# A change to a kernel

A Trainium2 kernel in Tile. Each change is traced through the code before it is run; then its result is given, and at the end why.

## The inputs

From the reference program:

~~~python
D_MODEL = 1024
BATCH = 1
SEQ = 512
DEPTH = 2
DEC_BATCH = 8
DEC_SEQ = 1
PAST_LEN = 1024
PAGE_SIZE = 128
N_A_LAYERS = DEPTH // 2
N_B_LAYERS = DEPTH - N_A_LAYERS
D_PLE = 256
EPS = 1e-6
D_RNN = (5 * D_MODEL) // 4
N_RG_BLOCKS = 16
RG_BLOCK = D_RNN // N_RG_BLOCKS
RG_CONV_W = 4
RG_C = 8.0
D_FF = 3 * D_MODEL
FFN_CONV_W = 3
HEAD_DIM = 64
N_HEADS = D_MODEL // HEAD_DIM
N_KV_HEADS = 2
HPG = N_HEADS // N_KV_HEADS
L_CMP = 32
D_CMP = 16
CMP_HIDDEN = 2 * HEAD_DIM
L_SLC = 64
N_SEL = 16
WINDOW = 512
Q_BLOCK = 128
ROPE_THETA = 10000.0
NEG = -1e30
kernel_name = 'hawk_nsa_yoco_decoder_step'
~~~

The reference program's inputs, by name, type and shape:

~~~text
x_prompt: float32 [1, 512, 1024]
x_sample: float32 [8, 1, 1024]
p_prompt: float32 [2, 1, 512, 256]
p_sample: float32 [2, 8, 1, 256]
cache_cmp_kv: float32 [80, 128, 2, 2, 64]
cache_slc_kv: float32 [80, 128, 2, 2, 64]
cache_win_kv: float32 [8, 512, 2, 2, 64]
state_rg_conv: float32 [1, 8, 3, 1280]
state_rg_h: float32 [1, 8, 1280]
state_ffn_conv: float32 [2, 8, 2, 6144]
page_table: int32 [8, 8]
g_mix: float32 [2, 1024]
g_ffn: float32 [2, 1024]
g_ple: float32 [2, 1024]
g_final: float32 [1024]
rg_w_in: float32 [1, 1024, 2560]
rg_conv_w: float32 [1, 4, 1280]
rg_conv_b: float32 [1, 1280]
rg_w_a: float32 [1, 16, 80, 80]
rg_b_a: float32 [1, 16, 80]
rg_w_x: float32 [1, 16, 80, 80]
rg_b_x: float32 [1, 16, 80]
rg_lambda: float32 [1, 1280]
rg_w_out: float32 [1, 1280, 1024]
g_kv: float32 [1024]
w_kv: float32 [1024, 768]
cmp_pos: float32 [32, 2, 64]
cmp_w1: float32 [2, 2048, 128]
cmp_b1: float32 [2, 128]
cmp_w2: float32 [2, 128, 64]
attn_w_qg: float32 [1, 1024, 1072]
attn_w_o: float32 [1, 1024, 1024]
ffn_w_up: float32 [2, 1024, 6144]
ffn_conv_w: float32 [2, 3, 6144]
ffn_conv_b: float32 [2, 6144]
ffn_w_down: float32 [2, 3072, 1024]
ple_w_in: float32 [2, 256, 1024]
ple_w_gate: float32 [2, 1024, 1024]
~~~

## The kernel

This version passes the check below. Parts that the changes do not touch are left out, as marked.

~~~python
from contextlib import ExitStack
import numpy as np
import concourse.bass as bass
import concourse.tile as tile
from concourse import mybir
from concourse._compat import with_exitstack
F32 = mybir.dt.float32
F32R = mybir.dt.float32r
BF = mybir.dt.bfloat16
I32 = mybir.dt.int32
AF = mybir.ActivationFunctionType
OP = mybir.AluOpType
AX = mybir.AxisListType
# ... lines 14 to 27 left out
CID, CRM, CG, CMD, CMC = 0, 128, 256, 384, 512
CVAL, CMB, CBLK, CPM = 640, 644, 652, 666
CCOS, CSIN, CW = 667, 667 + NT, 667 + 2 * NT
def constants():
# ... lines 32 to 48 left out
    c[:, CMB:CMB + 8] = (p[:, None] // 16 == np.arange(8)[None, :])
# ... lines 50 to 94 left out
def kernel_body(ctx: ExitStack, tc: tile.TileContext, I, O):
    nc = tc.nc
    act, dve, pool, pe, sp = nc.scalar, nc.vector, nc.gpsimd, nc.tensor, nc.sync
    P = ctx.enter_context(tc.tile_pool(name="sb", bufs=1))
    scope = ctx.enter_context(ExitStack())
    PP = scope.enter_context(tc.tile_pool(name="ps", bufs=1, space=PSUM))
    pbuf = dict(mm=3, tr=2)
    def T(dt=F32):
        return P.tile([128, TC], dt, name="t", tag="t", bufs=T_BUFS)
    def W(dt=F32R):
        return P.tile([128, 1024], dt, name="w", tag="w", bufs=W_BUFS)
# ... lines 106 to 109 left out
    def TR():
        return PP.tile([128, 512], F32, name="tr", tag="tr", bufs=pbuf["tr"])
    def f32(ap):
        return ap.bitcast(F32)
    def k3(ap, a):
        return ap.rearrange("p (a b) -> p a b", a=a)
    def halves(ap):
        return ap.rearrange("p (h n) -> p h n", h=2)
    def split(src, hi, lo, hi_eng=None, lo_eng=None):
        if hi_eng is None or hi_eng is act:
            act.activation(hi, src, AF.Copy)
        else:
            hi_eng.tensor_copy(hi, src)
        (lo_eng or dve).tensor_sub(lo, src, f32(hi))
    def mm3(out, wh, wl, xh, xl, start, stop):
        pe.matmul(out, wh, xh, start=start, stop=False)
        pe.matmul(out, wh, xl, start=False, stop=False)
        pe.matmul(out, wl, xh, start=False, stop=stop)
    cst = P.tile([128, CCOS], F32, name="cst")
# ... lines 129 to 131 left out
    ident = cst[:, CID:CID + 128]
    def x_in():
        xp = I["x_prompt"][0]
        raws = [W(F32) for _ in range(4)] + [RAW()]
# ... lines 136 to 140 left out
        sp.dma_start(cst[:, 128:CCOS], I["consts"][:, 128:CCOS])
        for tb in range(5):
            rows = 128 if tb < 4 else NS
            for q in range(0, 8, 4):
                ps = TR()
                for a in range(4):
                    pe.transpose(ps[:, a * rows:(a + 1) * rows],
                                 raws[tb][:rows, (q + a) * 128:(q + a + 1) * 128], ident[:rows, :rows])
                eng = act.copy if q else dve.tensor_copy
                eng(x[:, q:q + 4, tb * 128:tb * 128 + rows], k3(ps[:, :4 * rows], 4))
    sp.dma_start(ident, I["consts"][:, 0:128])
    dve.memset(onesf, 1.0)
    voff = {n: sum(r for _, r in VECS[:q]) for q, (n, _) in enumerate(VECS)}
# ... lines 154 to 156 left out
    sml = P.tile([128, 64], F32, name="sml")
    rgs = P.tile([128, 2, 10], F32, name="rgs")
    def rg_scales():
        lam = vec[:, voff["rg_lambda"]:voff["rg_lambda"] + 10]
        z, a, b, c = (sml[:, 10 * q:10 * q + 10] for q in range(4))
        dve.tensor_scalar(a, lam, -1.0, None, op0=OP.mult)
        dve.tensor_tensor(b, a, lam, op=OP.min)
        act.activation(z, b, AF.Exp)
        dve.tensor_scalar(b, z, 2.0, None, op0=OP.add)
        dve.reciprocal(c, b)
        dve.tensor_mul(z, z, c)
        dve.tensor_mul(b, z, z)
        dve.tensor_scalar(c, b, 1.0 / 17, 1.0 / 15, op0=OP.mult, op1=OP.add)
        for q in (13, 11, 9, 7, 5, 3, 1):
            dve.tensor_mul(c, c, b)
            dve.tensor_scalar(c, c, 1.0 / q, None, op0=OP.add)
        dve.tensor_mul(c, c, z)
        dve.tensor_scalar(a, a, 0.0, None, op0=OP.max)
        dve.scalar_tensor_tensor(a, c, 2.0, a, op0=OP.mult, op1=OP.add)
        dve.tensor_scalar(rgs[:, 0, :], a, 4.0, None, op0=OP.mult)
        dve.tensor_scalar(rgs[:, 1, :], a, -8.0, None, op0=OP.mult)
    class Stream:
# ... lines 179 to 183 left out
        def add(self, load, cols, views):
# ... lines 185 to 188 left out
        def ahead(self, limit=None):
# ... lines 190 to 192 left out
            while self.nsplit < top and len(self.live) < W_BUFS // 2:
# ... lines 194 to 197 left out
                hi, lo = W(), W()
                h = hi[:, :k * m].rearrange("p (k m) -> p k m", k=k)
                l = lo[:, :k * m].rearrange("p (k m) -> p k m", k=k)
                split(src, h, l)
# ... lines 202 to 223 left out
    def add_cols(w, K, c0, n):
# ... lines 225 to 227 left out
        ws.add(load, K * 256, [
# ... lines 229 to 232 left out
    def add_pin(w):
# ... lines 234 to 236 left out
        ws.add(load, 2048, [
            (lambda raw, q=q: (k3(raw[:, :2048], 2)[:, :, q * 512:(q + 1) * 512], 2, 512)) for q in range(2)])
    def add_out10(w):
        wv = w.rearrange("(k p) n -> p k n", p=128)
        for n in range(8):
            def load(raw, n=n):
                sp.dma_start(k3(raw[:, :1280], 10), wv[:, :, n * 128:(n + 1) * 128])
            ws.add(load, 1280, [(lambda raw, q=q: (k3(raw[:, :1280], 10)[:, 5 * q:5 * q + 5, :], 5, 128))
                                for q in range(2)])
    def add_gates(m):
        n = 2 * len(gate_tiles(m))
        ws.add(lambda raw: sp.dma_start(raw[:, :n * 128], I["gates"][:, GOFF[m]:GOFF[m + 1]]), n * 128,
               [lambda raw: (k3(raw[:, :n * 128], n), n, 128)])
    def add_ffn(i):
        wu = I["ffn_w_up"][i].rearrange("(k p) (s n) -> p k s n", p=128, s=2)
        wd = I["ffn_w_down"][i]
        def up(j):
# ... lines 254 to 257 left out
            ws.add(load, 2048, [
# ... lines 259 to 278 left out
    def emit_k(ps, h, l, ki, xh, xl, first, last, m=128):
# ... lines 280 to 284 left out
    def dense(N, K, rhs, post, kouter=1, parts=1, m=128, n0=0, mid=None, at=None):
        n = n0
        while n < N:
            g = min(kouter if n == n0 else 1, N - n)
            us = [[ws.take() for _ in range(parts)] for _ in range(g)]
            pss = [MM() for _ in range(g)]
# ... lines 291 to 299 left out
            for a in range(g):
                for u, _ in us[a]:
# ... lines 302 to 305 left out
    class Norm:
        def __init__(self):
            self.acc, self.n = None, 0
        def add(self, xj):
            sq = T()
            act.activation(sq[:, :NT], xj, AF.Square)
            if self.acc is None:
                self.acc = sq
            else:
                (dve if self.n == 7 else pool).tensor_add(self.acc[:, :NT], self.acc[:, :NT], sq[:, :NT])
            self.n += 1
        def rstd(self):
            acc = self.acc[:, :NT]
            ps = TR()
# ... lines 320 to 325 left out
            dve.tensor_scalar(v, k3(ps[:, 0:10], 5)[:, :, 0], 1.0 / D, EPS, op0=OP.mult, op1=OP.add)
            dve.tensor_scalar(yi, v.bitcast(I32), -0.5, 1597463007.0, op0=OP.mult, op1=OP.add)
            dve.tensor_scalar(v2, v, -0.5, None, op0=OP.mult)
            yc = yi.bitcast(F32)
            for _ in range(3):
                dve.tensor_mul(t, yc, yc)
                dve.tensor_mul(t, t, v2)
                dve.scalar_tensor_tensor(y, t, 1.5, yc, op0=OP.add, op1=OP.mult)
                yc = y
            return y
        def bcast(self, y):
            r = T()
            ps = TR()
            for c in range(4):
                pe.transpose(ps[:, c * 128:(c + 1) * 128], y[:, c:c + 1].to_broadcast([128, 128]), ident)
            act.copy(r[:, 0:NP], ps)
            ps = TR()
            pe.transpose(ps[:, 0:128], y[:, 4:5].to_broadcast([128, 128]), ident)
            act.copy(r[:, NP:NT], ps[:, 120:128])
            return r
        def full(self):
            return self.bcast(self.rstd())
    def make_xg(xj, g):
        h, l = T(F32R), T(F32R)
        act.activation(h[:, :NT], xj, AF.Copy, scale=g)
        dve.scalar_tensor_tensor(l[:, :NT], xj, g, f32(h[:, :NT]), op0=OP.mult, op1=OP.subtract)
        return h, l
    def evac_scaled(dst, ps, r):
        with tc.high_priority():
            dve.tensor_mul(halves(dst), ps[:, :, 0:HN], halves(r[:, :NT]))
    rgo = [("g", m) for m in range(10)] + [("y", m) for m in range(10)]
    add_dense(I["rg_w_in"][0], 8, DR, 10)
    wy = I["rg_w_in"][0].rearrange("(k p) n -> p k n", p=128)
    for kind, m in rgo:
        if kind == "g":
            add_gates(m)
        else:
            def load(raw, m=m):
                sp.dma_start(k3(raw[:, :1024], 8), wy[:, :, m * 128:(m + 1) * 128])
            ws.add(load, 1024, [lambda raw: (k3(raw[:, :1024], 8), 8, 128)])
    add_out10(I["rg_w_out"][0])
    add_ffn(0)
    add_dense(I["ple_w_gate"][0], 8, 0, 8)
    add_dense(I["w_kv"], 8, 0, 6)
    ws.stop, ws.cstop = len(ws.units), len(ws.chunks)
    wg = I["attn_w_qg"][0].rearrange("(k p) n -> p k n", p=128)
    ws.add(lambda raw: sp.dma_start(k3(raw[:, :384], 8), wg[:, :, 1024:1072]), 384,
           [lambda raw: (k3(raw[:, :384], 8), 8, 48)])
    add_dense(I["attn_w_qg"][0], 8, 0, 8)
    stop_qg = len(ws.units), len(ws.chunks)
    add_dense(I["attn_w_o"][0], 8, 0, 8)
    add_ffn(1)
    add_dense(I["ple_w_gate"][1], 8, 0, 8)
    x_in()
    nm = Norm()
    xg = [make_xg(x[:, j, :], V("g_mix", j)) for j in range(8)]
    for j in range(8):
        nm.add(x[:, j, :])
    ws.ahead()
    rstd = nm.full()
    rg_t, rg_p, rg_o = T(), T(), T()
    sp.dma_start(rg_t[:, 0:320], I["rg_state"])
    hst = rg_t[:, 0:240].rearrange("p (k m b) -> p k m b", k=3, m=10)
    h0 = k3(rg_t[:, 240:320], 10)
    pre = k3(rg_p[:, 0:80], 10)
    tm2 = k3(rg_p[:, 80:160], 10)
    cw = vec[:, voff["rg_conv_w"]:voff["rg_conv_w"] + 40].rearrange("p (k m) -> p k m", k=4)
    for k in range(3):
        dst = pre if k == 0 else tm2
        pool.tensor_mul(dst, hst[:, k], cw[:, k, :].unsqueeze(2).to_broadcast([128, 10, 8]))
        if k:
            pool.tensor_add(pre, pre, tm2)
    sp.dma_start(O["rg_conv_sample"][0][:, 0:2, :], I["state_rg_conv"][0][:, 1:3, :])
    pti = P.tile([128, 8], I32, name="pti")
    ptf = P.tile([128, 8], F32, name="ptf")
    idx = P.tile([128, 8], I32, name="idx")
    ptab = I["page_table"]
    for q in range(8):
        sp.dma_start(pti[16 * q:16 * q + 16, :], bass.AP(tensor=ptab.tensor, offset=ptab.offset + q,
                                                        ap=[[0, 16], [8, 8], [1, 1]]))
    dve.tensor_copy(ptf, pti)
    dve.tensor_scalar(idx, ptf, 16.0, cst[:, CPM:CPM + 1], op0=OP.mult, op1=OP.add)
    def gather(cache, b):
        t = RAW()
        pool.indirect_dma_start(
            out=t, out_offset=None, in_=cache.rearrange("n (q r) j g d -> (n q) (r j g d)", r=8),
            in_offset=bass.IndirectOffsetOnAxis(ap=idx[:, b:b + 1], axis=0))
        return t.rearrange("p (r j c) -> p r j c", r=8, j=2)
    st_c = k3(rg_o[:, 0:110], 11)
    st_h = k3(rg_o[:, 110:200], 9)
    xcs = [None] * 10
    xq = []
    def post_xr(m, ps):
        xr, xc = T(), T()
        pool.memset(xr[:, 0:3], 0.0)
        evac_scaled(xr[:, 3:3 + NT], ps, rstd)
        act.activation(xc[:, :NT], xr[:, 3:3 + NT], AF.Identity, scale=V("rg_conv_w", 30 + m), bias=V("rg_conv_b", m))
# ... lines 423 to 426 left out
    def conv_xr():
        m, xr, xc = xq.pop(0)
        for d in (1, 2, 3):
            dve.scalar_tensor_tensor(xc[:, :NP], xr[:, 3 - d:3 - d + NP], V("rg_conv_w", (3 - d) * 10 + m),
                                     xc[:, :NP], op0=OP.mult, op1=OP.add)
        pool.tensor_add(xc[:, NP:NT], xc[:, NP:NT], pre[:, m, :])
        h, l = T(F32R), T(F32R)
        split(xc[:, :NT], h[:, :NT], l[:, :NT])
# ... lines 435 to 439 left out
    def gates(m):
# ... lines 441 to 443 left out
        pr, pi = MM(), MM()
        for gi, ps in enumerate((pr, pi)):
# ... lines 446 to 449 left out
        act.activation(halves(r[:, :NT]), pr[:, :, 0:HN], AF.Sigmoid, bias=V("rg_b_a", m))
        act.activation(halves(i[:, :NT]), pi[:, :, 0:HN], AF.Sigmoid, bias=V("rg_b_x", m))
# ... lines 452 to 456 left out
    def decay(m):
        r = rr[m][:, :NT]
        ae = aa[m] = T()
        act.activation(ae[:, :NT], r, AF.Exp, scale=rgs[:, 1, m:m + 1])
        act.activation(r, r, AF.Tanh, scale=rgs[:, 0, m:m + 1])
    def ratio(m):
        t, a = rr[m][:, :NT], aa[m][:, :NT]
        dve.scalar_tensor_tensor(a, a, 1.0, t, op0=OP.add, op1=OP.mult)
        dve.tensor_scalar(a, a, -1.0, 1.0, op0=OP.mult, op1=OP.add)
    def root(m):
        act.activation(rr[m][:, :NT], rr[m][:, :NT], AF.Sqrt)
    def drive(m):
        t, a, u = rr[m][:, :NT], aa[m][:, :NT], xi[m][:, :NT]
        dve.scalar_tensor_tensor(t, a, 1.0, t, op0=OP.add, op1=OP.mult)
        pool.memset(t[:, 0:1], 1.0)
        (dve if m % 3 == 2 else pool).tensor_mul(u, t, u)
    def scan(m):
        h, a, u = rr[m], aa.pop(m)[:, :NT], xi.pop(m)[:, :NT]
        dve.tensor_tensor_scan(h[:, :NP], a[:, :NP], u[:, :NP], 0.0, op0=OP.mult, op1=OP.add)
# ... lines 476 to 483 left out
    def out_split(m):
        h, l = T(F32R), T(F32R)
        split(zz.pop(m)[:, :NT], h[:, :NT], l[:, :NT])
        yh[m] = (h, l)
    def y_unit(m, mid):
        def post(_, ps):
            z = zz[m] = T()
            evac_scaled(z[:, :NT], ps, rstd)
# ... lines 492 to 497 left out
    def slot(i):
        for w in SLOTS[i].split():
# ... lines 500 to 512 left out
    def state_rows(stash, nr, dst):
        w = nr * 10
        ps = TR()
        tc.keep_in_program_order(pe.transpose(ps[:w, 0:128], stash.rearrange("p r m -> p (r m)"), ident))
# ... lines 517 to 522 left out
    def ple_load(i):
        t = [T() for _ in range(3)]
# ... lines 525 to 529 left out
    def ple_in(t):
        ph, pl = [T(F32R) for _ in range(2)], [T(F32R) for _ in range(2)]
        for a in range(2):
            for col, blocks in ((0, [(t[q // 2][:, (q % 2) * 256 + a * 128:(q % 2) * 256 + (a + 1) * 128], 128)
                                     for q in range(4)]),
                                (NP, [(t[2][:NS, a * 128:(a + 1) * 128], NS)])):
                ps = TR()
                n = 0
                for src, rows in blocks:
                    pe.transpose(ps[:, n:n + rows], src, ident[:rows, :rows])
                    n += rows
                split(ps[:, :n], ph[a][:, col:col + n], pl[a][:, col:col + n])
# ... lines 542 to 558 left out
    def into_x(gname, goff, nm, out):
        def post(n, ps):
            xn = x[:, n, :]
            dve.tensor_add(halves(xn), halves(xn), ps[:, :, 0:HN])
            if nm is not None:
                out.append(make_xg(xn, V(gname, goff + n)))
                nm.add(xn)
        return post
    def ffn_state(i):
        a, b = T(), T()
        for k, t in enumerate((a, b)):
# ... lines 570 to 572 left out
            pool.tensor_mul(v, v, w.unsqueeze(2).to_broadcast([128, 48, 8]))
# ... lines 574 to 577 left out
    def ffn(i, xg, rstd, pv, nm, xgn):
# ... lines 579 to 581 left out
        def half(j, ps):
            up, t = T(), T()
            pool.memset(up[:, 0:2], 0.0)
            evac_scaled(up[:, 2:2 + NT], ps, rstd)
            pool.tensor_copy(st[:, :, j], up[:, NP:NP + 10])
            act.activation(t[:, :NT], up[:, 2:2 + NT], AF.Identity, scale=V("ffn_conv_w", 144 * i + 96 + j), bias=V("ffn_conv_b", 48 * i + j))
            for d in (1, 2):
                dve.scalar_tensor_tensor(t[:, :NP], up[:, 2 - d:2 - d + NP], V("ffn_conv_w", 144 * i + (2 - d) * 48 + j),
                                         t[:, :NP], op0=OP.mult, op1=OP.add)
            pool.tensor_add(t[:, NP:NT], t[:, NP:NT], pv[:, j, :])
            return t
        def post(q, ps, j):
            tiles[q] = half(j + 24 * q, ps)
            if q:
# ... lines 596 to 599 left out
                split(a, h[:, :NT], l[:, :NT])
                hh[j] = (h, l)
        first = True
        for kind, v in ffn_order():
# ... lines 604 to 606 left out
            else:
                last = v == 2
                rhs = [hh.pop(8 * v + k) for k in range(8)]
                if last:
                    xg.clear()
# ... lines 612 to 614 left out
                if last:
                    pins.append(pin_units(ple_in(pl)))
                dense(8, 8, rhs, p, n0=4)
        return st
    def ffn_state_out(i, st):
        for q0, n in ((0, 4), (4, 1)):
            ps = TR()
            for q in range(n):
                pe.transpose(ps[:96, q * 128:(q + 1) * 128],
                             st.rearrange("p r t -> p (r t)")[:, (q0 + q) * 96:(q0 + q + 1) * 96], ident)
            t = T()
            act.copy(t[:96, :n * 128], ps[:96, :n * 128])
            for q in range(n):
                for e in range(2):
                    r = 2 * (q0 + q) + e
                    dst = O["ffn_conv_prompt"][i, 0, r] if r < 2 else O["ffn_conv_sample"][i, r - 2, 1]
                    sp.dma_start(dst.rearrange("(m p) -> m p", p=128),
                                 t[e * 48:(e + 1) * 48, q * 128:(q + 1) * 128])
    def ple(i, xg, rstd, pin, after):
        def post(n, ps):
            z = T()
            evac_scaled(z[:, :NT], ps, rstd)
            act.activation(z[:, :NT], z[:, :NT], AF.Sigmoid)
            (dve if n == 7 else pool).tensor_mul(z[:, :NT], z[:, :NT], pin[n][:, :NT])
            dve.tensor_add(x[:, n, :], x[:, n, :], z[:, :NT])
            after(n)
        dense(8, 8, xg, post, kouter=2)
    nm, xgn = Norm(), []
    pv = ffn_state(0)
    p = into_x("g_ffn", 0, nm, xgn)
    dense(4, 10, yh, p, parts=2, kouter=2)
    state_rows(st_c, 11, lambda r: rows10(O["rg_conv_prompt"][0, 0, r] if r < 3 else O["rg_conv_sample"][0, r - 3, 2]))
    state_rows(st_h, 9, lambda r: rows10(O["rg_h_prompt"][0, 0] if r < 1 else O["rg_h_sample"][0, r - 1]))
    rg_t = rg_p = rg_o = None
    dense(8, 10, yh, p, parts=2, n0=4)
    yh = None
    rstd = nm.full()
    nm, xgp = Norm(), []
    st = ffn(0, xgn, rstd, pv, nm, xgp)
    rstd = nm.full()
    ffn_state_out(0, st)
    nmk, xgk = Norm(), []
    def after0(n):
        xgk.append(make_xg(x[:, n, :], V("g_kv", n)))
        nmk.add(x[:, n, :])
    ple(0, xgp, rstd, pins.pop(), after0)
    xgp = None
    cosT, sinT = T(), T()
    sp.dma_start(cosT[:, :NT], I["consts"][:, CCOS:CCOS + NT])
    sp.dma_start(sinT[:, :NT], I["consts"][:, CSIN:CSIN + NT])
    rmat = cst[:, CRM:CRM + 128]
    ws.rawlimit = 1
    w1h = [[T(F32R) for _ in range(4)] for _ in range(2)]
    w1l = [[T(F32R) for _ in range(4)] for _ in range(2)]
    for j in range(2):
        raw = RAW()
        sp.dma_start(k3(raw, 16), I["cmp_w1"][j].rearrange("(k p) e -> p k e", p=128))
        for q in range(4):
            split(raw[:, q * 512:(q + 1) * 512], w1h[j][q][:, 0:512], w1l[j][q][:, 0:512])
    def w1(j, k):
        a = slice((k % 4) * 128, (k % 4 + 1) * 128)
        return w1h[j][k // 4][:, a], w1l[j][k // 4][:, a]
    w2r = T()
    sp.dma_start(k3(w2r[:, 0:128], 2), I["cmp_w2"].rearrange("j e d -> e j d"))
    w2a = T()
    for c, d in ((0, 0), (64, 0), (128, 64)):
        dve.tensor_copy(w2a[:, c:c + 64], w2r[:, d:d + 64])
    w2h, w2l = T(F32R), T(F32R)
    split(w2a[:, :192], w2h[:, :192], w2l[:, :192])
    posr = T()
    sp.dma_start(posr[:32, 0:128], I["cmp_pos"].rearrange("l j d -> l (j d)"))
    ps = TR()
    pe.transpose(ps[:, 0:32], posr[:32, 0:128], ident[:32, :32])
    posf = P.tile([128, 2, 16], F32, name="posf")
    poshl = P.tile([128, 2, 16, 2], F32R, name="poshl")
    for j in range(2):
        for l2 in range(2):
            dve.tensor_copy(posf[l2 * 64:(l2 + 1) * 64, j, :],
                            ps[j * 64:(j + 1) * 64, 0:32].rearrange("p (k l) -> p k l", l=2)[:, :, l2])
    act.activation(poshl[:, :, :, 0], posf, AF.Copy)
    dve.tensor_sub(poshl[:, :, :, 1], posf, f32(poshl[:, :, :, 0]))
    nrm_y = nmk.rstd()
    rstd = nmk.bcast(nrm_y)
    kv = [None] * 6
    def post_kv(n, ps):
        kv[n] = T()
        evac_scaled(kv[n][:, :NT], ps, rstd)
    dense(6, 8, xgk, post_kv, kouter=2)
    xgk = None
    def rope(src):
        ps = MM()
# ... lines 706 to 709 left out
        pool.tensor_mul(rot[:, :NT], src[:, :NT], cosT[:, :NT])
        dve.tensor_mul(halves(tmp[:, :NT]), ps[:, :, 0:HN], halves(sinT[:, :NT]))
# ... lines 712 to 717 left out
    vst = [[T(F32R), T(F32R)] for _ in range(2)]
    def vstack(br, tb, src):
        dst = vst[br][tb // 2].rearrange("p n -> p n")[:, 0:512].rearrange("p (t g s d) -> p t g s d", t=2, g=2, s=2)
        split(k3(src, 2), dst[:, tb % 2, :, 0, :], dst[:, tb % 2, :, 1, :])
    for tb in range(4):
        pa, pb = TR(), TR()
        c0 = tb * 128
        for q in range(4):
            pe.transpose(pa[:, q * 128:(q + 1) * 128], kv[q][:, c0:c0 + 128], ident)
        for q in range(2):
            pe.transpose(pb[:, q * 128:(q + 1) * 128], kv[4 + q][:, c0:c0 + 128], ident)
# ... lines 729 to 737 left out
    pa, pb = TR(), TR()
    for q in range(4):
        pe.transpose(pa[:NS, q * 128:(q + 1) * 128], kv[q][:, NP:NT], ident)
    for q in range(2):
        pe.transpose(pb[:NS, q * 128:(q + 1) * 128], kv[4 + q][:, NP:NT], ident)
# ... lines 743 to 752 left out
    knh, knl = P.tile([128, 8], F32R, name="knh"), P.tile([128, 8], F32R, name="knl")
    split(kv[2][:, NP:NT], knh, knl)
    ps = TR()
# ... lines 756 to 762 left out
    ps = TR()
    for j in range(2):
        pe.transpose(ps[:, 2 * j:2 * j + 2], brow[0:2, j * 128:(j + 1) * 128], ident[:2, :2])
    bias = P.tile([128, 2, 3], F32, name="bias")
    dve.tensor_copy(bias[:, :, 0:2], k3(ps[:, 0:4], 2))
    for j in range(2):
        dve.scalar_tensor_tensor(bias[:, j, 2:3], bias[:, j, 0:1], V("cmp_b1", j), bias[:, j, 1:2],
                                 op0=OP.add, op1=OP.add)
    skh, skl = T(F32R), T(F32R)
    svf = [T() for _ in range(2)]
    for t in (skh, skl):
        pool.memset(f32(t[:, 0:512]), 0.0)
    kch, kcl = P.tile([128, 2, 64], F32R, name="kch"), P.tile([128, 2, 64], F32R, name="kcl")
    vcp = [T(F32R) for _ in range(2)]
# ... lines 777 to 792 left out
    def s1_t(gr, j, i):
        if i == 0:
            s1_rows(gr, j)
        h, l = W(), W()
        hv_, lv_ = (q[:, 0:128 * NB].rearrange("p (t q b) -> p t q b", t=2, b=NB) for q in (h, l))
        for b0, n in ((0, 4), (4, 2)):
            ps = TR()
            for b in range(n):
                pe.transpose(ps[:, b * 128:(b + 1) * 128], gts[gr, j][b0 + b][:, i * 128:(i + 1) * 128], ident)
# ... lines 802 to 808 left out
    def s1_m(gr, j, i):
        if j == 0 and i == 0:
            hps[gr] = MM()
        ps = hps[gr][:, j, 0:NH]
# ... lines 813 to 820 left out
        if i == 3:
            t, a, b = T(), T(F32R), T(F32R)
            act.activation(t[:, :NH], ps, AF.Gelu_apprx_tanh, bias=bias[:, j, 2:3])
            split(t[:, :NH], a[:, :NH], b[:, :NH])
# ... lines 825 to 827 left out
    def s1_out(gr):
# ... lines 829 to 832 left out
        ps = MM()
        mm3(ps[:, 0, 0:NH], w2h[:, 0:128], w2l[:, 0:128], hka, hkb, True, True)
# ... lines 835 to 842 left out
        for g in range(2):
            a = slice(g * 64, (g + 1) * 64)
            src = kc[a, g, 0:ns, :]
            kd = [k3(q[a, 0:512], 8)[:, b0:b0 + ns, 0:63] for q in (skh, skl)]
            split(src, kd[0], kd[1])
# ... lines 848 to 853 left out
        for e in range(2):
            a, c = slice(e * 64, (e + 1) * 64), slice(e * 32, e * 32 + 31)
            split(kc[a, :, 2, 0:31], kch[a, :, c], kcl[a, :, c])
        vc_ = T(F32R)
        vch, vcl = vc_[:32, 0:128], vc_[:32, 128:256]
        split(ps[0:31, 1, 256:384], vch[:31, :], vcl[:31, :])
# ... lines 860 to 882 left out
    xgm = [make_xg(x[:, j, :], V("g_mix", 8 + j)) for j in range(8)]
    ws.ahead()
    rstd8 = T()
    dve.tensor_scalar(rstd8[:, :NT], rstd[:, :NT], 0.125, None, op0=OP.mult)
    gz = T()
    def post_g(n, ps):
        dve.tensor_mul(halves(gz[:48, :NT]), ps[:48, :, 0:HN], halves(rstd[:48, :NT]))
        act.activation(gz[:48, :NT], gz[:48, :NT], AF.Sigmoid)
    dense(1, 8, xgm, post_g, m=48)
    gq = P.tile([128, 4, 16, 3], F32, name="gq")
    gs = P.tile([NS, 48], F32, name="gs")
    g128 = P.tile([128, 3], F32, name="g128")
    gcv = P.tile([128, 4, 16], F32, name="gcv")
    def gate_t():
        ps = TR()
        for tb in range(4):
            pe.transpose(ps[:, tb * 48:(tb + 1) * 48], gz[:48, tb * 128:(tb + 1) * 128], ident[:48, :48])
        pe.transpose(ps[:NS, 192:240], gz[:48, NP:NT], ident[:48, :48])
        act.copy(gq.rearrange("p t h c -> p t (h c)"), k3(ps[:, 0:192], 4))
        act.copy(gs, ps[:NS, 192:240])
        for b in range(NS):
            sp.dma_start(g128[16 * b:16 * b + 16, :], gs[b:b + 1, :].rearrange("p (h c) -> p h c", c=3))
        dve.tensor_mul(gcv, gq[:, :, :, 0], cst[:, CVAL:CVAL + 4].unsqueeze(2).to_broadcast([128, 4, 16]))
    cb = T(BF)
    idb, mdb, mcb = (cb[:, q * 128:(q + 1) * 128] for q in range(3))
    dve.tensor_copy(idb, ident)
    dve.tensor_copy(mdb, cst[:, CMD:CMD + 128])
    dve.tensor_copy(mcb, cst[:, CMC:CMC + 128])
    def qstack(src, e):
        t = T(F32R)
        a, o = slice(e * 64, (e + 1) * 64), slice((1 - e) * 64, (2 - e) * 64)
        act.activation(t[a, :NP], src[a, :NP], AF.Copy)
        pool.tensor_sub(t[o, :NP], src[a, :NP], f32(t[a, :NP]))
        return t
    pcT = {}
    def cmp_quad(qd):
        g = qd // 2
        ps = TR()
        sv = ps.rearrange("p (i h c) -> p i h c", i=4, h=4)
        pe.matmul(sv, idb, k3(mcb, 4).unsqueeze(2).to_broadcast([128, 4, 4, 32]), start=True, stop=False)
        for i in range(4):
            for p in range(2):
                h, l = (q[:, i * 128:(i + 1) * 128] for q in qst[2 * qd + p])
                out = sv[:, i, 2 * p:2 * p + 2, :]
                pe.matmul(out, h, k3(kch[:, g, :], 2), start=False, stop=False)
                pe.matmul(out, h, k3(kcl[:, g, :], 2), start=False, stop=False)
                pe.matmul(out, l, k3(kch[:, g, :], 2), start=False, stop=i == 3 and p == 1)
        return ps
    def cmp_soft(qd, ps):
        pr = T()
        p16 = k3(pr[:, 0:512], 16)
        s16 = P.tile([128, 3, 16], F32, name="s16", tag="s16", bufs=2)
        dve.tensor_reduce(s16[:, 0, :], k3(ps, 16), AX.X, OP.max, negate=True)
        dve.tensor_tensor(p16, k3(ps, 16), s16[:, 0, :].unsqueeze(2).to_broadcast([128, 16, 32]), op=OP.add)
        act.activation(pr[:, 0:512], pr[:, 0:512], AF.Exp)
        dve.tensor_reduce(s16[:, 1, :], p16, AX.X, OP.add)
        dve.reciprocal(s16[:, 2, :], s16[:, 1, :])
        dve.tensor_mul(k3(s16[:, 2, :], 4), k3(s16[:, 2, :], 4), gcv[:, :, 4 * qd:4 * qd + 4])
        pool.tensor_mul(p16, p16, s16[:, 2, :].unsqueeze(2).to_broadcast([128, 16, 32]))
        return pr
    def cmp_t(qd, pr):
        pt = TR()
        for i in range(4):
            pe.transpose(pt[:, i * 128:(i + 1) * 128], pr[:, i * 128:(i + 1) * 128], ident)
        h, l = T(F32R), T(F32R)
        split(pt, h[:, :NP], l[:, :NP])
        pcT[qd] = (h, l)
    qt, qr, qst, cq, qs_ = {}, [None] * 8, {}, {}, {}
    pc = T()
    sq = T()
    qpt = []
    def post_q(n, ps):
        if n == 0:
            gate_t()
        else:
            after_q(n - 1)
        if n == 6:
            for q in range(6):
                qpt.append(W() if q < 4 else T(F32R))
                pool.memset(f32(qpt[q][:, 0:1024 if q < 4 else 128]), 0.0)
        t = qt[n] = T()
        evac_scaled(t[:, :NT], ps, rstd8)
        qst[n] = T(F32R), T(F32R)
        split(t[:, :NP], qst[n][0][:, :NP], qst[n][1][:, :NP])
    def after_q(n):
        t = qt.pop(n)
        r = qr[n] = rope(t)
        for which, src in ((0, t), (1, r)):
            dve.tensor_copy(sq[:, which * 64 + n * 8:which * 64 + n * 8 + 8], src[:, NP:NT])
        if n % 2:
            cq[n // 2] = cmp_soft(n // 2, cmp_quad(n // 2))
            if n > 1:
                cmp_t(n // 2 - 1, cq.pop(n // 2 - 1))
    kst, k0 = {}, {}
    def kstack(g, br):
        if br == 0:
            k0[g] = T(F32R)
        src = kv[2 + 2 * br]
        h, l = T(F32R), T(F32R)
        s = src[g * 64:(g + 1) * 64, :NP]
        hg = h[g * 64:(g + 1) * 64, :NP]
        oth = slice((1 - g) * 64, (2 - g) * 64)
        act.activation(hg, s, AF.Copy)
        act.activation(h[oth, :NP], s, AF.Copy)
        dve.tensor_sub(l[g * 64:(g + 1) * 64, :NP], s, f32(hg))
        dve.tensor_sub(l[oth, :NP], s, f32(hg))
        kst[br, g] = (h, l)
        for q in range(2):
            c = q * 256 + br * 128
            pool.tensor_copy(k0[g][:, c:c + 128], f32(kst[br, g][q][:, 0:128]))
# ... lines 993 to 995 left out
    mk = P.tile([128, 4, 16], F32, name="mk")
    def col(i):
        return st8[:, i:i + 1]
    svs, prev = {}, []
    def sample_k(b):
        gt = raws.pop(b)
        kw = kws.pop(b)
        kh, kl = W(), W()
        wh, wl = T(F32R), T(F32R)
        pss = []
        for q in range(3):
            ps = TR()
            for r in range(4):
                src = gt[:, 4 * q + r, 0, :] if q < 2 else kw[:, r * 128:(r + 1) * 128]
                pe.transpose(ps[:, r * 128:(r + 1) * 128], src, ident)
            dst = [t[:, q * 512:(q + 1) * 512] for t in (kh, kl)] if q < 2 else [wh[:, 0:512], wl[:, 0:512]]
            split(ps, *dst)
# ... lines 1013 to 1020 left out
        prev.append((kh, kl, wh, wl))
# ... lines 1022 to 1027 left out
    def sample_s(b, part):
        kh, kl, wh, wl = prev[0]
        for q in range(0 if part else 2):
            a = slice(q * 512, (q + 1) * 512)
            mm3(ps_sl[:, q, :], bq(qrh, b), bq(qrl, b), kh[:, a], kl[:, a], b == 0, b == NS - 1)
        if part:
            prev.pop(0)
            mm3(ps_wc[:, 0, :], bq(qrh, b), bq(qrl, b), wh[:, 0:512], wl[:, 0:512], b == 0, b == NS - 1)
# ... lines 1036 to 1043 left out
    sqh, sql = T(F32R), T(F32R)
    def sq_split(which):
        a = slice(which * 64, which * 64 + 64)
        split(sq[:, a], sqh[:, a], sql[:, a])
    def sample_c():
        for b in range(NS):
            kb = [q[:, b * 64:(b + 1) * 64] for q in (skh, skl)]
            mm3(ps_wc[:, 1, 0:64], bq(qch, b), bq(qcl, b), kb[0], kb[1], b == 0, b == NS - 1)
    def sample_cs():
        pool.memset(pc[:, 0:64], 0.0)
        dve.tensor_reduce(col(0), ps_wc[:, 1, 0:63], AX.X, OP.max, negate=True)
        act.activation(pc[:, 0:63], ps_wc[:, 1, 0:63], AF.Exp, bias=col(0), accum_out=col(1))
        dve.reciprocal(col(2), col(1))
        dve.tensor_scalar(pc[:, 0:63], pc[:, 0:63], col(2), None, op0=OP.mult)
    def sample_i():
        ps = TR()
        pe.matmul(ps[:, 0:64], cst[:, CG:CG + 128], pc[:, 0:64], start=True, stop=True)
        isum = T()
        dve.tensor_copy(isum[:, 0:64], ps[:, 0:64])
        v = isum[:, 3:4]
        dve.tensor_reduce(mk[:, 0, 0:14],
                          bass.AP(tensor=v.tensor, offset=v.offset, ap=[list(v.ap[0]), [4, 14], [1, 5]]),
                          AX.X, OP.add)
        dve.tensor_reduce(col(3), mk[:, 0, 0:14], AX.X, OP.min)
        blkid = cst[:, CBLK:CBLK + 14]
        dve.scalar_tensor_tensor(mk[:, 1, 0:14], mk[:, 0, 0:14], col(3), blkid, op0=OP.is_equal, op1=OP.mult)
        dve.tensor_reduce(col(4), mk[:, 1, 0:14], AX.X, OP.max)
        dve.memset(mk[:, 2, :], 0.0)
        dve.tensor_scalar(mk[:, 2, 1:15], blkid, col(4), NEG, op0=OP.is_equal, op1=OP.mult)
        dve.tensor_scalar(pc[:, 0:63], pc[:, 0:63], g128[:, 0:1], None, op0=OP.mult)
    for b in range(3):
        sample_load(b)
    def ptiles(src, n, dg):
        res = []
        for q in range(n // 4):
            ps = TR()
# ... lines 1080 to 1087 left out
    def sample_p():
        ps = TR()
        pe.transpose(ps[:64, 0:128], pc[:, 0:64], ident)
        pe.transpose(ps[:8, 128:256], pn[:, 0:8], ident)
# ... lines 1092 to 1095 left out
        PS["s"] = ptiles(sl, 8, dgs[:, 0:128])
        PS["w"] = ptiles(pw, 4, dgs[:, 128:256])
        PS["o"] = T(), T()
    def sample_v(b):
# ... lines 1100 to 1108 left out
        ps = TR()
# ... lines 1110 to 1114 left out
    def sample_o():
        ps = TR()
        for b in range(NS):
            pe.transpose(ps[:, b * 16:(b + 1) * 16], PS["o"][b // 4][:16, (b % 4) * 128:(b % 4 + 1) * 128],
                         ident[:16, :16])
# ... lines 1120 to 1124 left out
        split(osm, osh, osl)
        PS.clear()
    U = [(2 * p + e, i) for p in range(8) for i in range(4) for e in range(2)]
    P_, PT_, OT = {}, {}, [None] * 8
    def scores(h, i):
        g = h // 8
        n = 128 * (i + 1)
        ps = (TR() if i < 2 and h < 2 else MM().rearrange("p a b -> p (a b)"))
        l = qs_[h][:, i * 128:(i + 1) * 128]
        if i == 0:
            sv = k3(ps[:, 0:256], 2)
            for q in range(2):
                pe.matmul(ps[:, 0:256], l, k0[g][:, q * 256:(q + 1) * 256], start=q == 0, stop=False)
            pe.matmul(sv, idb, mdb.unsqueeze(1).to_broadcast([128, 2, 128]), start=False, stop=True)
        else:
            ps2 = i > 1 or h > 1
            sv = k3(ps[:, 0:1024 if ps2 else 512], 2)[:, :, 0:n]
            for br in range(2):
                for q in range(2):
                    pe.matmul(sv[:, br, :], l, kst[br, g][q][:, 0:n], start=q == 0 and (br == 0 or ps2), stop=False)
            for br in range(2):
                pe.matmul(sv[:, br, i * 128:n], idb, mdb, start=False, stop=ps2 or br == 1)
        s = P.tile([128, 4, 2], F32, name="sm", tag="sm", bufs=6)
        if i < 2:
            t = T()
            p = [t[:, 0:256], t[:, 256:512]]
        else:
            p = [T(), T()]
        dve.tensor_reduce(s[:, 0, :], sv, AX.X, OP.max, negate=True)
        for br in range(2):
            act.activation(p[br][:, 0:n], sv[:, br, :], AF.Exp, bias=s[:, 0, br:br + 1],
                           accum_out=s[:, 1, br:br + 1])
        P_[h, i] = (p, s)
        if i == 3:
            qs_.pop(h)
    def scales(h, i):
        p, s = P_[h, i]
        dve.reciprocal(s[:, 2, :], s[:, 1, :])
        dve.tensor_mul(s[:, 3, :], s[:, 2, :], gq[:, i, h, 1:3])
        d = P.tile([128, 2, 128], F32, name="dg", tag="dg", bufs=4)
        pool.tensor_mul(d, ident.unsqueeze(1).to_broadcast([128, 2, 128]),
                        s[:, 3, :].unsqueeze(2).to_broadcast([128, 2, 128]))
        P_[h, i] = (p, d)
    def transp(h, i):
        p, d = P_.pop((h, i))
        for br in range(2):
            ps = TR()
            for j in range(i + 1):
                pe.matmul(ps[:, j * 128:(j + 1) * 128], p[br][:, j * 128:(j + 1) * 128], d[:, br, :],
                          start=True, stop=True)
            hp, e, pr = h // 2, h % 2, i // 2
            if e == 0 and i % 2 == 0:
                PT_[hp, br, pr] = [[T(F32R) for _ in range(2)], None, [T(F32R) for _ in range(2)]]
            b = PT_[hp, br, pr]
            c = (i % 2) * 128
            if pr == 0:
                split(ps[:, 0:128], *(q[:, e * 256 + c:e * 256 + c + 128] for q in b[0]))
            else:
                if i == 2:
                    b[e] = [W(), W()]
                split(k3(ps[:, 0:384], 3), *(k3(q[:, 0:768], 3)[:, :, c:c + 128] for q in b[e]))
            if i % 2:
                split(ps[:, i * 128:(i + 1) * 128], *(q[:, e * 128:(e + 1) * 128] for q in b[2]))
    def pv(p, pr):
        g, qd = p // 4, p // 2
        o = PP.tile([128, 512], F32, name="o", tag="o", bufs=pbuf["o"])
        for e in range(2):
            vc = vcp[g][:, ((2 * p + e) % 4) * 128:((2 * p + e) % 4 + 1) * 128]
            for q in range(2):
                pe.matmul(o[:, e * 256:(e + 1) * 256], vc, pcT[qd][q][:, pr * 256:(pr + 1) * 256],
                          start=e == 0 and q == 0, stop=False)
        if p % 2 and pr:
            pcT.pop(qd)
        for br in range(2):
            ta, tb, td = PT_.pop((p, br, pr))
            for j in range(2 * pr + 2):
                v = vst[br][j // 2][:, 0:512].rearrange("p (t g c) -> p t g c", t=2, g=2)[:, j % 2, g, :]
                if j == 2 * pr + 1:
                    for q in range(2):
                        pe.matmul(k3(o, 2)[:, :, 128:256], v, k3(td[q][:, 0:256], 2),
                                  start=False, stop=br == 1 and q == 1)
                elif pr == 0:
                    for q in range(2):
                        pe.matmul(o, v, ta[q][:, 0:512], start=False, stop=False)
                else:
                    for e, t in enumerate((ta, tb)):
                        for q in range(2):
                            pe.matmul(o[:, e * 256:(e + 1) * 256], v, t[q][:, j * 256:(j + 1) * 256],
                                      start=False, stop=False)
        tmp = T()
        if pr == 0:
            OT[p] = T()
        of = OT[p]
        act.copy(tmp[0:64, :NP], o[64:128, :])
        for e in range(2):
            c = slice(e * 256, (e + 1) * 256)
            dve.tensor_add(of[e * 64:(e + 1) * 64, pr * 256:(pr + 1) * 256], tmp[0:64, c], o[0:64, c])
        if pr:
            hh, ll = T(F32R), T(F32R)
            split(of[:, :NP], hh[:, :NP], ll[:, :NP])
# ... lines 1225 to 1230 stand in the diff
        if 0 <= u < len(U):
            transp(*U[u])
        if 0 <= u + LA < len(U):
            if u + LA == 24:
                kstack(1, 0)
                kstack(1, 1)
            h, i = U[u + LA]
# ... lines 1238 to 1250 stand in the diff
                sample_o()
        if u >= LP + 3 and (u - LP) % 8 == 3:
            pv((u - LP) // 8, 0)
        if u >= LP + 7 and (u - LP) % 8 == 7:
            pv((u - LP) // 8, 1)
    dense(7, 8, xgm, post_q)
    def post_q7(n, ps):
        t = qt[7] = T()
        evac_scaled(t[:, :NT], ps, rstd8)
        qst[7] = T(F32R), T(F32R)
        act.activation(qst[7][0][:, :NP], t[:, :NP], AF.Copy)
        dve.tensor_copy(sq[:, 56:64], t[:, NP:NT])
        dve.tensor_sub(qst[7][1][:, :NP], t[:, :NP], f32(qst[7][0][:, :NP]))
        sq_split(0)
    with tc.manual_schedule():
        scope.close()
        PP = scope.enter_context(tc.tile_pool(name="ps", bufs=1, space=PSUM))
        pbuf = dict(mm=2, tr=3, o=1)
        dense(8, 8, xgm, post_q7, n0=7, at={2: lambda: after_q(6), 4: lambda: sample_k(0)})
        qch, qcl = qpad(0, sqh, 144, qpt[0]), qpad(0, sql, 144, qpt[1])
        sample_k(1)
        qr[7] = rope(qt.pop(7))
        dve.tensor_copy(sq[:, 120:128], qr[7][:, NP:NT])
        ps_wc = MM()
        ps = cmp_quad(3)
        qst.clear()
        sample_c()
        sq_split(1)
        qrh, qrl = qpad(1, sqh, 144, qpt[2]), qpad(1, sql, 144, qpt[3])
        cq[3] = cmp_soft(3, ps)
        cmp_t(2, cq.pop(2))
        sample_cs()
        sample_k(2)
        qah, qal = qpad(1, sqh, 16, qpt[4]), qpad(1, sql, 16, qpt[5])
        qch = qcl = skh = skl = None
        ps_sl = MM()
        for b in range(NS):
            if b and b + 2 < NS:
                sample_k(b + 2)
            if b >= 6:
                attend(2 * b - 16)
            sample_s(b, 0)
            if b >= 6:
                attend(2 * b - 15)
            sample_s(b, 1)
            if b == 0:
                sample_i()
                cmp_t(3, cq.pop(3))
            if b in (1, 2):
# ... lines 1300 to 1339 stand in the diff
    pbuf = dict(mm=3, tr=2)
    for jt in range(8):
        for q, s in zip(OT[jt], (osh, osl)):
            pool.tensor_copy(q[:, NP:NT], f32(s[:, jt, :]))
    ws.stop, ws.rawlimit = None, RAW_BUFS
    ws.ahead()
    nm, xgn = Norm(), []
    pvf = ffn_state(1)
    p = into_x("g_ffn", 8, nm, xgn)
    dense(4, 8, OT, p, kouter=2)
    dense(8, 8, OT, p, n0=4)
    OT = None
    rstd = nm.full()
    nm, xgp = Norm(), []
    st = ffn(1, xgn, rstd, pvf, nm, xgp)
    rstd = nm.full()
    ffn_state_out(1, st)
    nmf = Norm()
    yt = [[T(), T()] for _ in range(4)]
    ys = T(), T()
    fin = {}
    def after1(n):
        nmf.add(x[:, n, :])
        fin[n] = T()
        act.activation(fin[n][:, :NT], x[:, n, :], AF.Copy, scale=V("g_final", n))
        if n:
            final_t(n - 1)
    def final_t(n):
        t = fin.pop(n)
        ps, ps2 = TR(), TR()
        for tb in range(4):
            pe.transpose(ps[:, tb * 128:(tb + 1) * 128], t[:, tb * 128:(tb + 1) * 128], ident)
        pe.transpose(ps2[:, 0:128], t[:, NT - 128:NT], ident)
        q, a = n // 4, slice((n % 4) * 128, (n % 4 + 1) * 128)
        for tb in range(4):
            (dve.tensor_copy if tb % 2 else act.copy)(yt[tb][q][:, a], ps[:, tb * 128:(tb + 1) * 128])
        dve.tensor_copy(ys[q][:, a], ps2[:, 0:128])
    ple(1, xgp, rstd, pins.pop(), after1)
    y = nmf.rstd()
    final_t(7)
    for tb in range(4):
        for q in range(2):
# ... lines 1382 to 1384 left out
            else:
                dve.tensor_scalar(t, t, y[:, tb:tb + 1], None, op0=OP.mult)
            sp.dma_start(O["y_prompt"][0, tb * 128:(tb + 1) * 128, q * 512:(q + 1) * 512], t)
    for q in range(2):
        t = ys[q][:, 0:512]
        dve.tensor_scalar(t, t, y[:, 4:5], None, op0=OP.mult)
# ... lines 1391 to 1396 left out
_PACKED = [n for n, _ in VECS] + ["rg_w_a", "rg_w_x", "state_rg_h"]
# ... lines 1398 to 1404 left out
def kernel(**inputs):
# ... lines 1406 to 1415 left out
    return tuple(r.results[0]["out_" + n] for n, _ in _OUTS)
~~~

## The check

Each version is built for the chip and then run in the instruction-level simulator with its race detector on. The run must end, and the outputs must be finite and agree with the reference within bounds. A version can fail by a data race, a semaphore race, a deadlock, NaN or inf, wrong values, a read of memory that it has not written, or a refusal by the build. The simulator fills memory that was never written with NaN and refuses most reads of bytes that still belong to an earlier tile. Tile gives a tile its slot at its first write; tiles of one tag take their slots in the order in which the code first writes them, while other ready work may be reordered; a deadlock over slots is found when the kernel is built. The race detector takes semaphore waits and drains, with what follows from them, as order. Queue order serves between TensorE's matmuls and transposes, except in the row-tile case below; on another engine it does not order a compute instruction's write after an earlier compute instruction's read, whatever the distance. It also counts as data races, when nothing orders them, two engines on one PSUM bank and 32-partition quadrant, reads included; two matmuls from different row tiles of one tiling mode into one bank and quadrant; and two Pool instructions in which different Q7 cores both read or both write the same 16 partitions, the cores being counted from each operand's start partition. A wait on an engine's compute instruction covers its earlier compute instructions. Most reads of SBUF or PSUM bytes last written under another tensor's name are refused, padding included.

## Change 1, to the kernel above

~~~diff
--- before.py
+++ after.py
@@ -1225,6 +1225,7 @@
             OT[p] = (hh, ll)
             qr[p] = None
     LA, LS, LP = 4, 3, 1
+    UM, UP = 2, 1
     def attend(u):
         if 0 <= u + LS < len(U):
             scales(*U[u + LS])
@@ -1238,13 +1239,13 @@
             scores(h, i)
             if i == 2 and h + 2 < 16:
                 qs_[h + 2] = qstack(qr[h // 2 + 1], h % 2)
-        if u == 0:
+        if u == UP:
             sample_p()
         if u == 40:
             ws.cstop = None
             ws.ahead()
-        if u >= 2:
-            b = u - 2
+        if u >= UP + 2:
+            b = u - UP - 2
             if b < NS:
                 sample_v(b)
             elif b == NS:
@@ -1300,40 +1301,41 @@
                 kstack(0, b - 1)
             if b in (3, 4):
                 qs_[b - 3] = qstack(qr[0], b - 3)
+        qrh = qrl = prev = None
+        ps_n = TR()
+        mm3(ps_n[:, 0:8], qah[:, 0:128], qal[:, 0:128], knh, knl, True, True)
+        qah = qal = None
+        maskb = cst[:, CMB:CMB + 8]
+        sl, pw, pn, dgs = W(F32), T(), T(), T()
+        dve.tensor_tensor(sl[:, 0:1024].rearrange("p (r k e) -> p r k e", r=8, e=8),
+                          ps_sl.rearrange("p a (r k e) -> p (a r) k e", k=16, e=8),
+                          mk[:, 2, :].unsqueeze(1).unsqueeze(3).to_broadcast([128, 8, 16, 8]), op=OP.add)
+        dve.tensor_reduce(col(11), ps_wc[:, 0, :], AX.X, OP.max, negate=True)
+        act.activation(pw[:, 0:512], ps_wc[:, 0, :], AF.Exp, bias=col(11), accum_out=col(12))
+        attend(0)
+        dve.tensor_mul(mk[:, 3, 0:8], ps_n[:, 0:8], maskb)
+        dve.tensor_reduce(col(5), mk[:, 3, 0:8], AX.X, OP.add)
+        dve.tensor_reduce(col(6), sl[:, 0:1024], AX.X, OP.max)
+        dve.tensor_tensor(col(6), col(6), col(5), op=OP.max)
+        dve.tensor_scalar(col(7), col(6), -1.0, None, op0=OP.mult)
+        act.activation(sl[:, 0:1024], sl[:, 0:1024], AF.Exp, bias=col(7), accum_out=col(8))
+        act.activation(col(9), col(5), AF.Exp, bias=col(7))
+        dve.reciprocal(col(13), col(12))
+        dve.tensor_mul(col(13), col(13), g128[:, 2:3])
+        dve.tensor_scalar(dgs[:, 128:256], ident, col(13), None, op0=OP.mult)
+        attend(1)
+        dve.tensor_add(col(8), col(8), col(9))
+        dve.reciprocal(col(10), col(8))
+        dve.tensor_mul(col(10), col(10), g128[:, 1:2])
+        dve.tensor_scalar(dgs[:, 0:128], ident, col(10), None, op0=OP.mult)
+        dve.tensor_mul(col(9), col(9), col(10))
+        dve.tensor_scalar(pn[:, 0:8], maskb, col(9), None, op0=OP.mult)
+        ps_sl = ps_wc = None
+        for u in range(2, UM):
+            attend(u)
     xgm = rstd8 = None
     cosT = sinT = rstd = None
-    qrh = qrl = prev = isum = None
-    ps_n = TR()
-    mm3(ps_n[:, 0:8], qah[:, 0:128], qal[:, 0:128], knh, knl, True, True)
-    qah = qal = None
-    maskb = cst[:, CMB:CMB + 8]
-    dve.tensor_mul(mk[:, 3, 0:8], ps_n[:, 0:8], maskb)
-    dve.tensor_reduce(col(5), mk[:, 3, 0:8], AX.X, OP.add)
-    sl = W(F32)
-    dve.tensor_tensor(sl[:, 0:1024].rearrange("p (r k e) -> p r k e", r=8, e=8),
-                      ps_sl.rearrange("p a (r k e) -> p (a r) k e", k=16, e=8),
-                      mk[:, 2, :].unsqueeze(1).unsqueeze(3).to_broadcast([128, 8, 16, 8]), op=OP.add)
-    dve.tensor_reduce(col(6), sl[:, 0:1024], AX.X, OP.max)
-    dve.tensor_tensor(col(6), col(6), col(5), op=OP.max)
-    dve.tensor_scalar(col(7), col(6), -1.0, None, op0=OP.mult)
-    act.activation(sl[:, 0:1024], sl[:, 0:1024], AF.Exp, bias=col(7), accum_out=col(8))
-    act.activation(col(9), col(5), AF.Exp, bias=col(7))
-    pw = T()
-    dve.tensor_reduce(col(11), ps_wc[:, 0, :], AX.X, OP.max, negate=True)
-    act.activation(pw[:, 0:512], ps_wc[:, 0, :], AF.Exp, bias=col(11), accum_out=col(12))
-    dve.tensor_add(col(8), col(8), col(9))
-    dve.reciprocal(col(10), col(8))
-    dve.tensor_mul(col(10), col(10), g128[:, 1:2])
-    dve.tensor_mul(col(9), col(9), col(10))
-    pn = T()
-    dve.tensor_scalar(pn[:, 0:8], maskb, col(9), None, op0=OP.mult)
-    dve.reciprocal(col(13), col(12))
-    dve.tensor_mul(col(13), col(13), g128[:, 2:3])
-    dgs = T()
-    dve.tensor_scalar(dgs[:, 0:128], ident, col(10), None, op0=OP.mult)
-    dve.tensor_scalar(dgs[:, 128:256], ident, col(13), None, op0=OP.mult)
-    ps_sl = ps_wc = None
-    for u in range(0, len(U) + LP):
+    for u in range(UM, len(U) + LP):
         attend(u)
     scope.close()
     PP = scope.enter_context(tc.tile_pool(name="ps", bufs=1, space=PSUM))
~~~

### Trace

1. Hunks in order.
- Hunk 1 adds `UM, UP = 2, 1`.
- Hunk 2 moves `sample_p()` from u=0 to u=1 and shifts `sample_v(b)` and `sample_o()` by one trip. It touches tags "tr", "t", "w", and `sl`, `pw`, `pn`, `dgs`, `pc`.
- Hunk 3 moves the sample softmax into `tc.manual_schedule()` and reorders it, with `attend(0)` and `attend(1)` inserted. It touches `ps_n` ("tr", 3 slots), `ps_sl` and `ps_wc` ("mm", 2 slots), `mk`, and `st8` columns 5 to 13. The `xgm`, `cosT`, `sinT`, `rstd` resets now follow the block. The outer loop starts at u=2.

2. Does every u run once? The `b` loop calls `attend(2*b-16)` and `attend(2*b-15)` for b=6,7, giving u=-4..-1. Then come 0, 1, an empty `range(2, 2)`, and `range(2, 65)`, since `len(U)` = 8·4·2 = 64 and LP=1. With `b = u - 3`: u=3 gives `sample_v(0)`, u=10 gives `sample_v(7)`, u=11 gives `sample_o()`. All follow `sample_p()` at u=1, which creates `PS["o"]`. Outside `sample_o()`, `osh`/`osl` are read only after the loop. Coverage is complete.

3. `U[k]` = (2p+e, i) gives U[0]=(0,0), U[1]=(1,0), U[2]=(0,1), U[3]=(1,1), U[4]=(0,2), U[5]=(1,2). `attend(0)` traces `scales(1,1)`, `transp(0,0)`, `scores(0,2)` and `qs_[2] = qstack(qr[1], 0)`. `attend(1)` traces `scales(0,2)`, `transp(1,0)`, `scores(1,2)`, `qstack`, then `sample_p()`.

4. The "mm" slots: `scores(0,2)` has i=2 and takes `MM()`. `pbuf = dict(mm=2, ...)`, and `ps_wc` and `ps_sl` hold both slots. Do their last reads precede it? `ps_sl` is last read by the `dve.tensor_tensor(sl..., ps_sl...)` line. `ps_wc[:, 0, :]` is last read by the `pw` Exp, and `ps_wc[:, 1, ...]` earlier by `sample_cs`. All stand above `attend(0)`, and `ps_sl = ps_wc = None` comes later but adds no access. The releases depend on the accessors, so these two slots can free in time.

5. The "tr" slots, 3 of them: `ps_n` is written before `attend(0)`, and its one read, `dve.tensor_mul(mk[:, 3, 0:8], ps_n[:, 0:8], maskb)`, now stands after it. Inside, `transp(0,0)` takes two `TR()` tiles, one per `br`. The score tiles of u=-4..-1 were fully read by their reduce and Exp in `scores`. Live: `ps_n` plus two, which is 3. Should rotation hand a new tile the slot of `ps_n`: the sequence is `ps_n`, br0, br1, and the fourth tile is `transp(1,0)` in `attend(1)`, after the read. No cycle over slots forms here.

6. `st8` columns: `col(11)` is written before the `pw` Exp, which writes `col(12)`; `col(13)` comes from it after `attend(0)`. The chain `col(5)`, `col(6)`, `col(7)`, Exp into `col(8)`, then `col(9)`, is in order. `col(10)` is final before `dgs[:, 0:128]` and before `col(9) *= col(10)`. The arithmetic equals the old block. `mk[:, 2, :]` is written in `sample_i` at b=0. Operands and engines are unchanged.

7. What does `sample_p()` read, and who has written it in trace order at u=1? The block reads:
`dve.tensor_scalar(dgs[:, 128:256], ident, col(13), ...)`, `attend(1)`, ..., `dve.tensor_scalar(dgs[:, 0:128], ident, col(10), ...)`, ..., `dve.tensor_scalar(pn[:, 0:8], maskb, col(9), ...)`.
With `UP = 1`, `if u == UP: sample_p()` fires inside `attend(1)`. Its first lines are `pe.transpose(ps[:64, 0:128], pc[:, 0:64], ident)` and `pe.transpose(ps[:8, 128:256], pn[:, 0:8], ident)`.
`pc[:, 0:64]` was written in `sample_cs` and `sample_i`, so the first transpose is sound. `pn` was created by `sl, pw, pn, dgs = W(F32), T(), T(), T()`, and its only printed write is the last instruction of the block, six lines after `attend(1)`. The second transpose is therefore traced before any write to `pn`.

8. Could a dependency reorder it? Tile tracks dependencies from the access history in trace order: the later write to `pn[:, 0:8]` becomes a write after a read and is held behind the transpose. The transpose reads a tile that has never been written. Its bytes are those of an earlier "t" tile, a tag that has rotated many times by this point, or unwritten memory. The check refuses most such reads. The order holds on every schedule, because the trace order fixes it.

9. The same question for `dgs`: `PS["s"] = ptiles(sl, 8, dgs[:, 0:128])` in `sample_p` uses the left half, whose write also stands after `attend(1)`. Only `dgs[:, 128:256]` has been written, which serves `ptiles(pw, 4, dgs[:, 128:256])` correctly. Lines 1080 to 1087, which consume `dg`, are left out. The half passed in is unwritten at that point, which makes a second fault of the same kind, met after the `pn` transpose on the TensorE queue.

10. Is `attend(1)` really the call that runs `sample_p`? `attend(u)` tests `u == UP` with UP bound to 1 by `UM, UP = 2, 1`; the explicit `attend(1)` matches and no later u does. In the old code `sample_p()` ran at u=0 after the whole softmax block, so both writes preceded it. The move removed that order.

11. Could the build stop first? A tile gets its slot at its first write, and `pn` is read before that. Whether the builder rejects a read of a tile with no writer, the Trainium skill does not say. A slot cycle is conceivable, with the transpose needing the slot that the later write obtains, but no printed line establishes it. In either case the cause is the read of unwritten `pn`.

12. Remaining places. The "t" tiles `xgm`, `cosT`, `sinT`, `rstd`, `rstd8` lose their Python names later, with no new access; the values of `T_BUFS` and `W_BUFS` are left out, so the extra tiles live across `attend(0)` cannot be summed against them. Two engines on one bank: the DVE reduce and the ScalarE Exp on `ps_wc[:, 0, :]` are ordered through `col(11)`. `tc.high_priority` is not reached in the moved calls. No semaphore is written by hand.

13. Weighing. The fault certain on every schedule is the transpose of `pn[:, 0:8]` before its first write, followed by the use of `dgs[:, 0:128]` before its write. Slot pressure on "t" and a refusal at build are possible only and rest on unseen values or behaviour. NaN would appear downstream only if the read were let through. The forecast is a refused read of memory that was never written or still holds another tile's data.

Verdict before the run: it reads memory that it has not written, or goes out of bounds (chance of passing: 3 in 100).

### Result

The version read memory that it had not written, or went out of bounds.

~~~text
RuntimeError: Attempt to read data for sbuf tensor t_11185 (id: 1132) accessed memory that's potentially conflicting with
  - t_10562 (line 103, id: 1041)
~~~

## Trying a fix

Steps 7 and 9 found the two early reads: `t_11185` is likely `dgs`, read by `sample_p()` before the write of its left half, where bytes of the earlier "t" tile `t_10562` remain. Moving `attend(1)` below the `pn` write supplies both values and leaves the trip numbers alone.

~~~diff
--- before.py
+++ after.py
@@ -1324,5 +1324,4 @@
         dve.tensor_mul(col(13), col(13), g128[:, 2:3])
         dve.tensor_scalar(dgs[:, 128:256], ident, col(13), None, op0=OP.mult)
-        attend(1)
         dve.tensor_add(col(8), col(8), col(9))
         dve.reciprocal(col(10), col(8))
@@ -1332,4 +1331,5 @@
         dve.tensor_scalar(pn[:, 0:8], maskb, col(9), None, op0=OP.mult)
         ps_sl = ps_wc = None
+        attend(1)
         for u in range(2, UM):
             attend(u)
~~~

Both halves of `dgs` and `pn[:, 0:8]` are now written before `sample_p()` reads them, and `sl` and `pw` already were. No tile is added and every trip keeps its number. `pn` takes its "t" slot before the tiles of `attend(1)`, so one slot is held across that call; `T_BUFS` is left out, so a slot deadlock or a later hidden fault remains possible, but the failing version built with nearly the same load. Chance of passing: 83 in 100.

The patched version passed the check.

The patched version passed, so the reads in `sample_p()` now follow both writes and the slots suffice; it was not run on a chip. The pass does not show which tile was `t_11185`. The patch cures the fault and keeps `UM, UP = 2, 1` and the early `attend(0)`. It gives up the interleaving of `attend(1)` with the last six DVE instructions of the softmax block. No other printed place has the slip.

## Why change 1 failed

The rule comes from the check: most reads of bytes that still belong to an earlier tile are refused. In the original kernel `sample_p()` ran at u=0, after the whole softmax block.

On a chip the transpose would read stale bytes in place of the new token's weights, and `ptiles` would be handed an unwritten scale. The lines that consume both are left out, so the harm to the output is inferred.

The trace in hindsight. The forecast of the trace was right. Step 9 decided it; step 10 confirmed the order.

The failing run settles step 11: the build accepted the read of a tile with no earlier writer and found no slot cycle. That also settles the "t" and "w" slot doubt of step 12 for that version, and supports the slot counts of steps 4 and 5. The pass settles the same doubt for the patched version, where `pn` takes its slot before the tiles of `attend(1)`. The message names neither `pn` nor `dgs`.

Step 9 rested partly on the left-out body of `ptiles`. Step 12's statement on `tc.high_priority` rested partly on left-out lines.

To carry over. When calls of a pipelined step function are interleaved into a block of producer instructions, find which trip triggers each conditional consumer and check that every tile slice it reads is written earlier in trace order.
